# A change to a kernel

A Trainium2 kernel in raw Bass. Each change is traced through the code before it is run; then its result is given, and at the end why.

## The inputs

From the reference program:

~~~python
D_MODEL = 1024
BATCH = 1
SEQ = 512
DEPTH = 1
CHUNK = 64
Q_BLOCK = 128
FOX_HEADS = D_MODEL // 128
FOX_HD = 64
FOX_W = FOX_HEADS * FOX_HD
ML_HEADS = 4
ML_HD = D_MODEL // 8
ML_W = ML_HEADS * ML_HD
CONV_K = 4
N_MEM = 256
X_HEADS = 4
X_HD = D_MODEL // X_HEADS
D_FF = 4 * D_MODEL
N_BRANCH = 2
EPS = 1e-6
SPLIT_SIZES = (FOX_W, FOX_W, FOX_W, FOX_HEADS,
               2 * ML_W, ML_W, ML_W, ML_HEADS, ML_HEADS,
               N_BRANCH * D_MODEL)
IN_WIDTH = sum(SPLIT_SIZES)
SPLIT_POINTS = tuple(int(s) for s in np.cumsum(SPLIT_SIZES)[:-1])
kernel_name = "hybrid_fox_mlstm_gated_trunk"
_drawn_inputs = setup_inputs
def setup_inputs(seed: int = 0) -> dict:
    key = jax.random.key(seed)
    ks = jax.random.split(key, 32)
    f32 = jnp.float32
    def nrm(k, shape, fan_in):
        return jax.random.normal(k, shape, f32) * (fan_in ** -0.5)
    def gain(k, shape):
        return 1.0 + 0.02 * jax.random.normal(k, shape, f32)
    return {
        "x": jax.random.normal(ks[0], (BATCH, SEQ, D_MODEL), f32),
        "mem": jax.random.normal(ks[1], (BATCH, N_MEM, D_MODEL), f32),
        "norm_mix": gain(ks[2], (DEPTH, D_MODEL)),
        "norm_xattn": gain(ks[3], (DEPTH, D_MODEL)),
        "norm_mem": gain(ks[4], (DEPTH, D_MODEL)),
        "norm_mlp": gain(ks[5], (DEPTH, D_MODEL)),
        "w_in": nrm(ks[6], (DEPTH, D_MODEL, IN_WIDTH), D_MODEL),
        "b_fox_f": jax.random.uniform(ks[7], (DEPTH, FOX_HEADS), f32, 2.0, 5.0),
        "b_mlstm_i": 0.1 * jax.random.normal(ks[8], (DEPTH, ML_HEADS), f32),
        "b_mlstm_f": jax.random.uniform(ks[9], (DEPTH, ML_HEADS), f32, 3.0, 6.0),
        "b_gate": 0.01 * jax.random.normal(ks[10], (DEPTH, N_BRANCH * D_MODEL), f32),
        "conv_w": nrm(ks[11], (DEPTH, CONV_K, 2 * ML_W), CONV_K),
        "conv_b": 0.01 * jax.random.normal(ks[12], (DEPTH, 2 * ML_W), f32),
        "mlstm_norm": gain(ks[13], (DEPTH, ML_W)),
        "w_up_fox": nrm(ks[14], (DEPTH, FOX_W, D_MODEL), FOX_W),
        "w_up_mlstm": nrm(ks[15], (DEPTH, ML_W, D_MODEL), ML_W),
        "w_mix_out": nrm(ks[16], (DEPTH, D_MODEL, D_MODEL), D_MODEL),
        "w_xq": nrm(ks[17], (DEPTH, D_MODEL, D_MODEL), D_MODEL),
        "w_xkv": nrm(ks[18], (DEPTH, D_MODEL, 2 * D_MODEL), D_MODEL),
        "w_xo": nrm(ks[19], (DEPTH, D_MODEL, D_MODEL), D_MODEL),
        "w_mlp_in": nrm(ks[20], (DEPTH, D_MODEL, D_FF), D_MODEL),
        "w_mlp_out": nrm(ks[21], (DEPTH, D_FF, D_MODEL), D_FF),
        "norm_final": gain(ks[22], (D_MODEL,)),
    }
def setup_inputs(seed=0):
    import zlib
    import numpy as np
    out = dict(_drawn_inputs(seed))
    spreads = {}
    factors = {'norm_mix': 4.647,
     'norm_xattn': 8.0,
     'norm_mem': 8.0,
     'norm_mlp': 9.179,
     'b_mlstm_i': 64.0,
     'b_gate': 8.0,
     'conv_b': 24.327,
     'mlstm_norm': 8.0,
     'norm_final': 22.46}
    for name, (base, spread) in spreads.items():
        noise = np.random.default_rng([zlib.crc32(name.encode()), seed]).standard_normal(out[name].shape)
        drawn = base * np.exp(spread * noise) if base else spread * noise
        out[name] = __import__('jax').numpy.asarray(drawn.astype(out[name].dtype))
    for name, factor in factors.items():
        out[name] = (out[name] * factor).astype(out[name].dtype)
    return out
~~~

## The kernel

This version passes the check below. Parts that the changes do not touch are left out, as marked.

~~~python
from contextlib import ExitStack
import concourse.bass as bass
from concourse import mybir
F32 = mybir.dt.float32
F32R = mybir.dt.float32r
BF16 = mybir.dt.bfloat16
I32 = mybir.dt.int32
ALU = mybir.AluOpType
ACT = mybir.ActivationFunctionType
AX_X = mybir.AxisListType.X
P = 128
TOK = 512
NT = TOK // P
DM = 1024
KT = DM // P
FF = 4 * DM
MEM = 256
FOX_HEADS, FOX_HD = 8, 64
ML_HEADS, ML_HD = 4, 128
X_HEADS, X_HD = 4, 256
HALF_W = 512
CONV_K = 4
EPS = 1e-6
SEED = float(0x5F3759DF - 2 ** 30 - 2 ** 22)
HIDE = -1e30
C_FQ, C_FK, C_FV, C_FF = 0, 512, 1024, 1536
C_MQ, C_MK, C_MV, C_MO, C_MI, C_GF, C_GM = 1544, 2056, 2568, 3080, 3592, 3600, 4624
RING = 12
EDGE = 256
LOT = 4
STAGES = 3
WARM_UP = (6, 9)
LAST = FF // DM - 1
PRODUCTS = 7
SUM_OF = ((0, 0), (1, 1), (0, 1), (0, 1), (1, 1), (0, 0), (1, 0))
CHAIN = (0, 1, 0, 1, 0, 2, 0)
READ_BEFORE = {2: 0, 3: 1, 4: 2, 6: 4}
ADDED_BEFORE = {3: 2, 4: 1, 5: 0, 0: 5, 1: 4, 2: 3, 6: 6}
LAST_TILES = (0, 2, 1, 3)
PRODUCT = ((0, 0), (1, 0), (2, 0), (4, 2), (3, 1), (5, 3), (6, 0))
SUMMED = {1: (1, 0), 4: (2, 1), 2: (2, 0), 6: (3, 0)}
PAIRS = FOX_HEADS // 2
N_FOX = PAIRS * NT
N_ML = ML_HEADS * NT
N_X = X_HEADS * NT
X0 = N_ML
DECAY_TILES = [(i, j) for i in range(NT) for j in range(i)] + [(i, i) for i in range(NT)]
KB = 1024
ALIGN = 512
# ... lines 50 to 84 left out
UNITS = make_units()
UNIT = {u[0]: n for n, u in enumerate(UNITS)}
# ... lines 87 to 110 left out
HALVES = make_halves()
HALF_AT = {h[:3]: i for i, h in enumerate(HALVES)}
FIRST_HALF = {h[0]: i for i, h in reversed(list(enumerate(HALVES)))}
def group_end(n, j):
    return HALF_AT[(n, j, UNITS[n][3] // 4 - 1)] + 1
def kind(n):
    return UNITS[n][0].rstrip("0123456789")
def order(n):
    return int(UNITS[n][0][len(kind(n)):] or 0)
def by_tokens(n):
    return kind(n) in ("fox_v", "ml_v", "mix", "mem_v", "x_out")
def in_products(n):
    return UNITS[n][3] > KT
def unit_of(slab):
    return max(i for i in range(len(UNITS)) if SLAB0[i] <= slab)
def make_lots():
    lots, of_pair, freed, sum_no = [], {}, {}, {}
    buf, sums = 1, 0
# ... lines 129 to 156 left out
LOTS, LOT_OF, FREED, SUM_NO = make_lots()
LOADS = [sum(1 for x in LOTS[:i + 1] if x[3] == LOTS[i][3]) for i in range(len(LOTS))]
def free_after(pair):
    s = 2 * pair + 1 - RING
    if s < 0:
        return -1
    n = max(i for i in range(len(UNITS)) if SLAB0[i] <= s)
    return HALF_AT[(n, UNITS[n][5] - 1, (s - SLAB0[n]) // 4)]
def take_first(n, j):
    return kind(n) in ("up_fox", "up_ml") or UNITS[n][0] == "mem_v0" and j == 1
def make_steps():
    steps = []
    at = {}
    def before(h, *what):
        at.setdefault(h, ([], []))[0].extend(what)
    def after(h, *what):
        at.setdefault(h, ([], []))[1].extend(what)
    def first(name):
        return FIRST_HALF[UNIT[name]]
# ... lines 176 to 273 left out
    def second(p):
        n = unit_of(2 * p)
        return ((2 * p - SLAB0[n]) // 4 if kind(n).startswith("mlp") else p // 2) % 2 == 1
# ... lines 277 to 317 left out
    for step, n in steps:
# ... lines 319 to 322 left out
def trunk(nc, x, mem, norm_mix, norm_xattn, norm_mem, norm_mlp, w_in, b_fox_f, b_mlstm_i, b_mlstm_f,
# ... lines 324 to 328 left out
    with ExitStack() as ctx:
        def sem(name):
            return ctx.enter_context(nc.semaphore(name))
        def sb(name, shape, dt=F32):
            return ctx.enter_context(nc.sbuf_tensor(name, shape, dt))
# ... lines 334 to 370 left out
        def at(name, kb, shape, dt=F32):
            return nc.alloc_sbuf_tensor_at(name, shape, dt, offset=a0 + int(kb * KB))
# ... lines 373 to 377 left out
        A1 = 96
# ... lines 379 to 400 left out
        minus1 = at("minus1", 87.5, [P, P])
        ones = at("ones", 88, [P, P])
        forget = at("forget", 88.5, [P, NT + 2, 32])
        enter = at("enter", 89.5, [P, NT, 32])
        x_tok = at("x_tok", 24, [P, NT, DM])
        scaled = at("scaled", 72, [P, 2, DM])
        row_a = at("row_a", 80, [P, DM])
        row_b = at("row_b", 92, [P, DM])
        act2_hi, act2_lo = at("act2_hi", 0, [P, KT, TOK], F32R), at("act2_lo", 16, [P, KT, TOK], F32R)
        mem_k = at("mem_k", 32, [P, KT, MEM])
        h_tok = at("h_tok", 40, [P, NT, DM])
        mem_hi, mem_lo = at("mem_hi", 56, [P, KT, MEM], F32R), at("mem_lo", 64, [P, KT, MEM], F32R)
        mem_v = at("mem_v", 84, [P, MEM // P, DM])
        mem_tok = at("mem_tok", 86.5, [P, MEM // P, DM])
        x_prob = at("x_prob", 72, [P, 2, MEM])
        x_q = at("x_q", A1, [P, KT, TOK])
        x_prob_t = at("x_prob_t", A1 + 16, [P, X_HEADS, MEM // P, TOK])
        ff = at("ff", 56, [P, KT, TOK])
        ff_lo = at("ff_lo", 56, [P, KT, TOK], F32R)
        sa_hi, sb_hi = at("sa_hi", 32, [P, 4, TOK], F32R), at("sb_hi", 84, [P, 4, TOK // 2], F32R)
        square = at("square", A1, [P, 2, DM])
        mix_square = at("mix_square", 0, [P, HALF_W])
        result = at("result", A1 + 8, [P, 2, DM])
        two = [ctx.enter_context(nc.psum_tensor(f"bank{2 * i}", [P, 2, 512], F32)) for i in range(4)]
        bank = [two[i // 2][:, i % 2, :] for i in range(8)]
        s_xt = [sem(f"s_x{i}") for i in range(NT)]
        s_small = sem("s_small")
        s_const = sem("s_const")
        s_mem = sem("s_mem")
# ... lines 430 to 443 left out
        s_nhigh, s_nlow = sem("s_nhigh"), sem("s_nlow")
        s_w16 = sem("s_w16")
        s_grows, s_gturn = sem("s_grows"), sem("s_gturn")
        s_gate = sem("s_gate")
        s_gabs, s_gexp, s_gln, s_forget = sem("s_gabs"), sem("s_gexp"), sem("s_gln"), sem("s_forget")
        s_late = sem("s_late")
        s_rows, s_dhigh, s_dlow, s_sums = sem("s_rows"), sem("s_dhigh"), sem("s_dlow"), sem("s_sums")
        s_qhigh = sem("s_qhigh")
        s_fscore, s_fpeak, s_fexp, s_fprob = sem("s_fscore"), sem("s_fpeak"), sem("s_fexp"), sem("s_fprob")
        s_fturn, s_fpt, s_fvalue = sem("s_fturn"), sem("s_fpt"), sem("s_fvalue")
        s_score, s_peak, s_exp, s_prob = sem("s_score"), sem("s_peak"), sem("s_exp"), sem("s_prob")
        s_pturn, s_pt, s_value = sem("s_pturn"), sem("s_pt"), sem("s_value")
        s_yfh, s_yfl = sem("s_yfh"), sem("s_yfl")
        s_emt, s_hm = sem("s_emt"), sem("s_hm")
        s_numer = sem("s_numer")
        s_mturn, s_mgate, s_ymh, s_yml = sem("s_mturn"), sem("s_mgate"), sem("s_ymh"), sem("s_yml")
        s_conv_u = sem("s_conv_u")
        s_acc, s_tanh, s_silu = sem("s_acc"), sem("s_tanh"), sem("s_silu")
        s_merged, s_merh, s_merl = sem("s_merged"), sem("s_merh"), sem("s_merl")
        s_xv, s_oh, s_ol = sem("s_xv"), sem("s_oh"), sem("s_ol")
        s_relu2, s_ah, s_al = sem("s_relu2"), sem("s_ah"), sem("s_al")
        s_asum, s_sh, s_sl = sem("s_asum"), sem("s_sh"), sem("s_sl")
        s_edge, s_second_sum = sem("s_edge"), sem("s_second_sum")
        s_first_sum, s_root = sem("s_first_sum"), sem("s_root")
        s_eps, s_bias, s_seed = sem("s_eps"), sem("s_bias"), sem("s_seed")
# ... lines 469 to 474 left out
        def taken(eng, g):
            eng.wait_ge(s_taken[g % 2], g // 2 + 1)
        def group_done(eng, g):
            n = max(i for i in range(len(UNITS)) if GROUP0[i] <= g)
            eng.wait_ge(s_half, group_end(n, g - GROUP0[n]))
        def unit_done(eng, name):
            n = UNIT[name]
            eng.wait_ge(s_half, group_end(n, UNITS[n][5] - 1))
        def task(t):
            h, i = t // NT, t % NT
            return h, i, P * (i + 1)
        def bank_of(g):
            j = g - GROUP0[UNIT["mlp_in0"]]
            return bank[6 + j % 2 if j in (2, 3) else g % 2]
        def stage_pair(pair):
            lot, e, _ = LOT_OF[pair]
            return stage[LOTS[lot][3]][:, 2 * e:2 * e + 2, :]
        def lot_landed(eng, lot):
            eng.wait_ge(s_lot[LOTS[lot][3]], 16 * LOADS[lot])
        def folds(r, q, m):
            if r == LAST and q >= PRODUCTS - 2:
                return 2 * PRODUCTS * r + 2 * (PRODUCTS - 2) + 2 * m + q - (PRODUCTS - 2) + 1
            return 2 * PRODUCTS * r + 2 * q + m + 1
        def x_bank(h, d):
            return bank[(6 if h < X_HEADS - 1 else 2) + d]
        def decay_at(i):
            return P * i * (i + 1) // 2
        def decay_tile(i, j):
            return decay[:, decay_at(i) + P * j:decay_at(i) + P * j + P]
        def decay_sums(i, j):
            r, q = (i, 0) if i == j else (j, i - 1 - j)
            return bank[2 if i == j else 3][32 * r:32 * r + rows, P * q:P * q + P]
        n_norm = 3 * NT + 2
        def last_sum(i):
            tile = LAST_TILES[i]
            return folds(LAST, 5 + tile // 2, tile % 2)
        def norm_source(n):
            if n < NT:
                return x_tok[:, n, :]
            if n < NT + 2:
                return mem_tok[:, n - NT, :]
            i = (n - NT - 2) % NT
            return h_tok[:, LAST_TILES[i] if n >= n_norm else i, :]
        def norm_columns(n):
            return (slice(HALF_W, DM), slice(0, HALF_W)) if n >= n_norm else (slice(0, HALF_W), slice(HALF_W, DM))
        def by_square_root(n):
            return n < NT or n >= 2 * NT + 2
        def seeds(n):
            return n + 1 if n < NT else n - NT - 1
        def norm_gains(n):
            return ((row_a, s_row_a, 1), (row_b, s_row_b, 1), (row_a, s_row_a, 2),
                    (row_b, s_row_b, 2))[0 if n < NT + 2 else 1 + (n - NT - 2) // NT]
        def gain_of(pair, d):
            n = unit_of(2 * pair)
            if UNITS[n][1] != "w_in":
                return None
            c = 2 * pair + d - SLAB0[n]
            return gain_col[:, c:c + 1]
        def norm_target(n, b):
            ks = slice(4 * b, 4 * b + 4)
            if n < NT:
                return act1_hi[:, ks, P * n:P * n + P], act1_lo[:, ks, P * n:P * n + P]
            if n < NT + 2:
                i = n - NT
                return mem_hi[:, ks, P * i:P * i + P], mem_lo[:, ks, P * i:P * i + P]
            i = (n - NT - 2) % NT
            if n < 2 * NT + 2:
                return act2_hi[:, ks, P * i:P * i + P], act2_lo[:, ks, P * i:P * i + P]
            return act1_hi[:, ks, P * i:P * i + P], act1_lo[:, ks, P * i:P * i + P]
        @block.sync
        def _(sp):
            def load_x(i):
                sp.dma_start(x_tok[:, i, :], x[P * i:P * i + P, :]).then_inc(s_xt[i], 16)
            load_x(0)
            held = {}
            for lot, (n, c, half, buf) in enumerate(LOTS):
                _, w, row0, nk, col0, _ = UNITS[n]
                if half is None:
                    src = weights[w][row0 + LOT * P * c:row0 + LOT * P * (c + 1), col0:col0 + HALF_W]\
                        .rearrange("(k p) n -> p k n", p=P)
                else:
                    src = weights[w][row0:row0 + DM, HALF_W * half:HALF_W * (half + 1)]\
                        .rearrange("(u two p) n -> two p u n", two=2, p=P)[c]
                if buf in held:
                    what, count = FREED[held[buf]]
                    sp.wait_ge(s_low if what == "low" else s_wsum, count)
                elif buf == STAGES:
                    sp.wait_ge(s_nturn, 2 * n_norm)
                held[buf] = lot
                if lot < 2:
                    sp.dma_start(stage[buf][:, 0:2, :], src[:, 0:2, :]).then_inc(s_first[lot], 16)
                    sp.dma_start(stage[buf][:, 2:4, :], src[:, 2:4, :]).then_inc(s_lot[buf], 16)
                else:
                    sp.dma_start(stage[buf][:], src).then_inc(s_lot[buf], 16)
                if lot == 0:
                    load_x(1)
                if lot == 1:
                    load_x(2)
                    load_x(3)
                    row = 0
                    for v in (conv_w.rearrange("j (c p) -> (j c) p", p=P), conv_b.rearrange("(c p) -> c p", p=P),
                              b_gate.rearrange("(c p) -> c p", p=P), mlstm_norm.rearrange("(c p) -> c p", p=P)):
                        sp.dma_start(param_rows[row:row + v.shape[0], :], v).then_inc(s_param, 16)
                        row += v.shape[0]
            for i in range(NT):
                for s, c in zip(s_result, (slice(0, HALF_W), slice(HALF_W, DM))):
                    sp.wait_ge(s, i + 1)
                    tile = LAST_TILES[i]
                    sp.dma_start(out[P * tile:P * tile + P, c], result[:, i % 2, c]).then_inc(s_out[i % 2], 16)
            for s in s_out:
                sp.wait_ge(s, 16 * NT)
        @block.gpsimd
        def _(pool):
            n = 0
            def fill(ins):
                nonlocal n
                ins.then_inc(s_const, 1)
                n += 1
# ... lines 593 to 627 left out
            def small(dst, src):
                nonlocal n_small
                with nc.allow_non_contiguous_dma(reason="small parameters"):
                    pool.dma_start(dst, src, allow_slow_non_contiguous=True).then_inc(s_small, 16)
                n_small += 1
# ... lines 633 to 639 left out
            assert n_small == N_SMALL
            pool.wait_ge(s_value, X0)
            pool.wait_ge(s_hm, ML_HEADS)
            pool.dma_start(h_tok[:], x.rearrange("(i p) n -> p i n", p=P)).then_inc(s_residual, 16)
# ... lines 644 to 646 left out
            def load_row(row, gains, s):
                pool.dma_start(row[:], gains.partition_broadcast(P)).then_inc(s, 16)
# ... lines 649 to 664 left out
        def _(act):
            def copy(dst, src, **k):
                return act.activation(dst, src, ACT.Copy, **k)
            def high_weights(pair):
# ... lines 669 to 678 left out
                if gain_of(pair, 0) is None:
                    copy(w_hi[:, r:r + 2, :], stage_pair(pair)).then_inc(s_high, 1)
                    return
                if pair == 0:
# ... lines 683 to 686 left out
            def take(g):
# ... lines 688 to 695 left out
                elif k == "fox_k":
                    copy(fk_hi[:, j, :], b[:]).then_inc(s_qhigh, 1)
                elif k == "fox_v":
                    copy(fox_v[:, j, :], b[:]).then_inc(free, 1)
                elif k == "ml_v":
                    copy(ml_v[:, j, :], b[:]).then_inc(free, 1)
                elif k in ("conv_q", "conv_k"):
                    c = j + (4 if k == "conv_k" else 0)
                    if c == 0:
                        act.wait_ge(s_const, N_CONST)
                    if c >= 2:
                        act.wait_ge(s_acc, c - 1)
                    copy(conv_u[:, c % 2, 3:3 + TOK], b[:]).then_inc(s_conv_u, 1)
                    if c >= 2:
                        act.wait_ge(s_silu, c - 1)
                    act.wait_ge(s_prep, 1)
                    act.activation(conv_acc[:, c % 2, :], b[:], ACT.Identity, scale=conv_taps[:, c, 3:4],
                                   bias=conv_bias[:, c:c + 1]).then_inc(free, 1)
                elif k == "ml_o":
                    act.activation(ml_th[:, j, :], b[:], ACT.Tanh, scale=0.5).then_inc(free, 1)
                elif k in ("gate_fox", "gate_ml"):
                    t = 4 * order(n) + j
                    dst = gate_f[:, t, :] if k == "gate_fox" else gate_m[:, j, :]
                    if k == "gate_ml" and order(n) == 1:
                        act.wait_ge(s_merged, 4)
                    if k == "gate_ml" and order(n) == 0:
                        act.wait_ge(s_silu, 2 * 4)
                    col = t + (KT if k == "gate_ml" else 0)
                    act.wait_ge(s_prep, 1)
                    act.activation(dst, b[:], ACT.Tanh, scale=0.5, bias=gate_bias[:, col:col + 1]).then_inc(free, 1)
                elif k == "mem_k":
                    copy(mem_k[:, 4 * order(n) + j, :], b[:, 0:MEM]).then_inc(free, 1)
                elif k == "x_q":
                    act.activation(x_q[:, 4 * order(n) + j, :], b[:], ACT.Copy, scale=X_HD ** -0.5).then_inc(free, 1)
                elif k == "mem_v":
                    copy(mem_v[:, j, HALF_W * order(n):HALF_W * (order(n) + 1)], b[:]).then_inc(free, 1)
                elif k == "mlp_in":
                    a = 4 * order(n) + j
                    t = a % KT
                    act.activation(ff[:, t, :], b[:], ACT.Relu).then_inc(free, 1)
                    taken(act, g)
                    act.activation(ff[:, t, :], ff[:, t, :], ACT.Square).then_inc(s_relu2, 1)
                    act.wait_ge(s_relu2, a + 1)
                    toks = slice(0, TOK // 2 if t % 2 == 0 else TOK)
                    copy(act2_hi[:, t, toks], ff[:, t, toks]).then_inc(s_ah, 1)
            def norm(n):
                if n < NT:
                    act.wait_ge(s_xt[n], 16)
# ... lines 744 to 763 left out
            def root_seed(n):
                st, i = stat[:, n % 2, :], (n - NT - 2) % NT
                if n < NT:
                    act.wait_ge(s_eps, 1)
                else:
                    act.wait_ge(s_bias, n - 2 * NT - 1 + n // (4 * NT + 1))
                act.wait_ge(s_squares, n + 1)
                act.activation(st[:, 5:6], st[:, 0:1], ACT.Sqrt, scale=1.0 / DM,
                               bias=eps[:] if n < NT else first_bias[:, i:i + 1]).then_inc(s_seed, 1)
            def norm_first(n):
# ... lines 774 to 781 left out
                if stage_no == 1:
                    act.wait_ge(s_score, X0 + N_X)
                elif stage_no == 2:
                    unit_done(act, f"mlp_in{2 * LAST + 1}")
# ... lines 786 to 790 left out
            def norm_second(n):
                act.wait_ge(s_edge, 1)
                c = slice(0, EDGE)
                act.activation(square[:, 0, c], norm_source(n)[:, c], ACT.Square, accum_out=second_sum[:])\
                    .then_inc(s_second_sum, 1)
            def result_half(n):
                act.wait_ge(s_root, n - n_norm + 1)
                act.wait_ge(s_weighed, n - n_norm + 1)
                c = norm_columns(n)[0]
                act.activation(result[:, n % 2, c], norm_source(n)[:, c], ACT.Copy,
                               scale=stat[:, n % 2, 2:3]).then_inc(s_result[1], 1)
# ... lines 802 to 804 left out
            for step, n in steps:
# ... lines 806 to 826 left out
                elif step == "act_sums":
                    u = n % 4
                    act.wait_ge(s_asum, 3 * n + 1)
                    copy(act2_hi[:, 2 * u, TOK // 2:TOK], ff[:, 2 * u + 1, TOK // 2:TOK]).then_inc(s_sh, 1)
                    act.wait_ge(s_asum, 3 * n + 2)
                    copy(sa_hi[:, u, :], ff[:, 2 * u, :]).then_inc(s_sh, 1)
                    act.wait_ge(s_asum, 3 * n + 3)
                    copy(sb_hi[:, u, :], ff[:, 2 * u + 1, 0:TOK // 2]).then_inc(s_sh, 1)
                elif step == "conv_tanh":
                    act.wait_ge(s_acc, n + 1)
                    act.activation(conv_th[:, n % 2, :], conv_acc[:, n % 2, :], ACT.Tanh).then_inc(s_tanh, 1)
                elif step == "gate_rows":
                    act.wait_ge(s_gate, 1)
                    copy(gate_rows[:], bank[6][0:48, :]).then_inc(s_grows, 1)
                elif step == "gate_turn":
                    act.wait_ge(s_gabs, 1)
# ... lines 843 to 845 left out
                elif step == "decay":
                    for i, j in DECAY_TILES:
                        if i == j:
                            act.wait_ge(s_rows, 2)
                        else:
                            act.wait_ge(s_late, 2)
                        copy(decay_tile(i, j)[0:rows, :], decay_sums(i, j)).then_inc(s_dhigh, 1)
                elif step == "pair_exp":
                    keys = P * (n % NT + 1)
# ... lines 855 to 861 left out
                elif step == "pair_turned":
                    keys = P * (n % NT + 1)
                    act.wait_ge(s_fturn, n + 1)
                    if n >= 1:
                        act.wait_ge(s_fvalue, n)
                    copy(prob_t[:, :, 0:keys], two[2][:, :, 0:keys]).then_inc(s_fpt, 1)
                elif step == "probs" and n < X0:
                    _, _, keys = task(n)
# ... lines 870 to 915 left out
        def _(dve):
            links = [0]
            def link(ins):
                links[0] += 1
                ins.then_inc(s_chain, 1)
                dve.wait_ge(s_chain, links[0])
            def inverse_root(dst, half, tmp):
                link(dve.tensor_scalar(dst.bitcast(I32), half.bitcast(I32), -0.5, SEED, ALU.mult, ALU.add))
                for trip in range(3):
                    if dst.shape[1] == 1:
                        link(dve.scalar_tensor_tensor(tmp, dst, half, dst, ALU.mult, ALU.mult))
                    else:
                        link(dve.tensor_tensor(tmp, dst, dst, ALU.mult))
                        link(dve.tensor_tensor(tmp, tmp, half, ALU.mult))
                    link(dve.scalar_tensor_tensor(dst, tmp, 1.5, dst, ALU.add, ALU.mult))
            def root_of(n, dst, half, tmp, done=None):
                dve.wait_ge(s_seed, seeds(n))
                link(dve.reciprocal(dst, stat[:, n % 2, 5:6]))
                link(dve.scalar_tensor_tensor(tmp, dst, half, dst, ALU.mult, ALU.mult))
                ins = dve.scalar_tensor_tensor(dst, tmp, 1.5, dst, ALU.add, ALU.mult)
                if done:
                    ins.then_inc(s_root, 1)
                    dve.wait_ge(s_root, done)
                else:
                    link(ins)
            def half_mean_square(half, squares, width):
                link(dve.tensor_scalar(half, squares, -0.5 / width, -0.5 * EPS, ALU.mult, ALU.add))
            def low_weights(pair):
                dve.wait_ge(s_high, pair + 1)
                r = (2 * pair) % RING
                if gain_of(pair, 0) is None:
                    dve.tensor_tensor(w_lo[:, r:r + 2, :], stage_pair(pair), w_hi[:, r:r + 2, :].bitcast(F32),
                                      ALU.subtract).then_inc(s_low, 1)
                    return
                for d in range(2):
                    ins = dve.scalar_tensor_tensor(w_lo[:, r + d, :], stage_pair(pair)[:, d, :], gain_of(pair, d),
                                                   w_hi[:, r + d, :].bitcast(F32), ALU.mult, ALU.subtract)
                ins.then_inc(s_low, 1)
            def weight_sum(pair):
# ... lines 955 to 965 left out
                dve.tensor_tensor(dst, stage[LOTS[plus][3]][:, rows, :], stage[LOTS[minus][3]][:, rows, :],
                                  ALU.subtract).then_inc(s_wsum, 1)
            def quarter(h, c):
                return h_tok[:, 2 * h:2 * h + 2, HALF_W * c:HALF_W * (c + 1)]
# ... lines 970 to 993 left out
            def act_sums(v):
# ... lines 995 to 1000 left out
                dve.wait_ge(s_asum, 3 * v + 1)
                dve.tensor_tensor(a11, a22, a11, ALU.subtract).then_inc(s_asum, 1)
                dve.wait_ge(s_asum, 3 * v + 2)
                dve.tensor_tensor(a12, a12, a11, ALU.subtract).then_inc(s_asum, 1)
                dve.wait_ge(s_sh, 3 * v + 1)
                dve.tensor_tensor(ff_lo[:, 2 * u + 1, half:TOK], a22, act2_hi[:, 2 * u, half:TOK].bitcast(F32),
                                  ALU.subtract).then_inc(s_sl, 1)
                dve.wait_ge(s_asum, 3 * v + 3)
                dve.wait_ge(s_sh, 3 * v + 2)
                dve.tensor_tensor(ff_lo[:, 2 * u, :], ff[:, 2 * u, :], sa_hi[:, u, :].bitcast(F32), ALU.subtract)                   .then_inc(s_sl, 1)
                dve.wait_ge(s_sh, 3 * v + 3)
                dve.tensor_tensor(ff_lo[:, 2 * u + 1, 0:half], a12, sb_hi[:, u, :].bitcast(F32), ALU.subtract)                   .then_inc(s_sl, 1)
            def take(g):
                n = max(i for i in range(len(UNITS)) if GROUP0[i] <= g)
                j, k, b = g - GROUP0[n], kind(n), bank_of(g)
                free = s_taken[g % 2]
                if k == "fox_q":
                    dve.wait_ge(s_qhigh, j + 1)
                    dve.scalar_tensor_tensor(fq_lo[:, j, :], b[:], FOX_HD ** -0.5, fq_hi[:, j, :].bitcast(F32),
                                             ALU.mult, ALU.subtract).then_inc(free, 1)
                elif k == "fox_k":
                    dve.wait_ge(s_qhigh, PAIRS + j + 1)
                    dve.tensor_tensor(fk_lo[:, j, :], b[:], fk_hi[:, j, :].bitcast(F32), ALU.subtract)\
                       .then_inc(free, 1)
                elif k in ("conv_q", "conv_k"):
                    c = j + (4 if k == "conv_k" else 0)
# ... lines 1027 to 1034 left out
                elif k == "up_fox":
# ... lines 1036 to 1038 left out
                    dve.scalar_tensor_tensor(gate_f[:, t, :], gate_f[:, t, :], 1.0, b[:], ALU.add, ALU.mult)\
                       .then_inc(free, 1)
                elif k == "up_ml":
                    group_done(dve, g)
                    t = 4 * order(n) + j
                    taken(dve, GROUP0[UNIT[f"gate_ml{order(n)}"]] + j)
                    dve.scalar_tensor_tensor(gate_m[:, j, :], gate_m[:, j, :], 1.0, b[:], ALU.add, ALU.mult)\
                       .then_inc(free, 1)
                    taken(dve, g)
                    taken(dve, GROUP0[UNIT[f"up_fox{order(n)}"]] + j)
                    dve.tensor_tensor(gate_f[:, t, :], gate_f[:, t, :], gate_m[:, j, :], ALU.add)\
                       .then_inc(s_merged, 1)
                elif k in ("mix", "x_out"):
                    group_done(dve, g)
                    c = order(n)
                    if k == "mix":
                        dve.wait_ge(s_residual, 16)
                    else:
                        taken(dve, GROUP0[UNIT[f"mix{c}"]] + j)
                    dst = h_tok[:, j, HALF_W * c:HALF_W * (c + 1)]
                    dve.tensor_tensor(dst, b[:], dst, ALU.add).then_inc(free, 1)
                elif k == "mlp_in":
                    a = 4 * order(n) + j
                    t = a % KT
                    toks = slice(0, TOK // 2 if t % 2 == 0 else TOK)
                    dve.wait_ge(s_ah, a + 1)
                    dve.tensor_tensor(act2_lo[:, t, toks], ff[:, t, toks], act2_hi[:, t, toks].bitcast(F32),
                                      ALU.subtract).then_inc(s_al, 1)
            def silu(c):
                dst = ml_q[:, c, :] if c < 4 else ml_k[:, c - 4, :]
                dve.wait_ge(s_tanh, c + 1)
                dve.scalar_tensor_tensor(dst, conv_th[:, c % 2, :], 1.0, conv_acc[:, c % 2, :], ALU.add, ALU.mult)\
                   .then_inc(s_silu, 1)
# ... lines 1072 to 1084 left out
            def first_root_bias(i):
                dve.tensor_scalar(first_bias[:, i:i + 1], first_mean[:, i:i + 1], -2.0, None, ALU.mult)\
                   .then_inc(s_bias, 1)
            def norm_first(n):
                i = (n - NT - 2) % NT
                dve.wait_ge(s_first_sum, n - NT - 1)
                half_mean_square(first_mean[:, i:i + 1], first_sum[:, i:i + 1], DM)
                if by_square_root(n):
                    first_root_bias(i)
            def norm_second(n):
                i = NT - 1
                dve.wait_ge(s_second_sum, 1)
                link(dve.scalar_tensor_tensor(first_mean[:, i:i + 1], second_sum[:], -0.5 / DM, first_mean[:, i:i + 1],
                                              ALU.mult, ALU.add))
                first_root_bias(i)
# ... lines 1100 to 1116 left out
            for step, n in steps:
# ... lines 1118 to 1135 left out
                elif step == "norm_split":
                    for b in range(2):
                        hi, lo = norm_target(n, b)
                        dve.wait_ge(s_nhigh, 2 * n + b + 1)
                        src = bank[2 + 2 * (n % 2) + b][:].rearrange("p (k t) -> p k t", k=4)
                        dve.tensor_tensor(lo, src, hi.bitcast(F32), ALU.subtract).then_inc(s_nlow, 1)
                elif step == "parameters":
                    dve.wait_ge(s_pturned, 1)
# ... lines 1144 to 1148 left out
                    link(dve.tensor_copy(w16_hi, w16[:]))
                    dve.tensor_tensor(w16_lo, w16[:], w16_hi.bitcast(F32), ALU.subtract).then_inc(s_w16, 1)
                elif step == "conv_silu":
                    silu(n)
# ... lines 1153 to 1164 left out
                elif step == "decay":
# ... lines 1166 to 1171 left out
                    for i, j in DECAY_TILES:
                        dve.wait_ge(s_dhigh, len(DECAY_TILES) - (NT if i > j else 0))
                        dve.tensor_tensor(decay_tile(i, j)[32:32 + rows, :], decay_sums(i, j),
                                          decay_tile(i, j)[0:rows, :].bitcast(F32), ALU.subtract).then_inc(s_dlow, 1)
                    dve.wait_ge(s_dlow, len(DECAY_TILES))
                    dve.tensor_copy(decay[64:P, :], decay[0:64, :].bitcast(F32)).then_inc(s_dlow, 1)
# ... lines 1178 to 1202 left out
                elif step == "probs":
                    h, i, keys = task(n)
                    i2, row = n % 2, FOX_HEADS + task(n)[0]
                    dve.wait_ge(s_score, n + 1)
                    link(dve.tensor_reduce(ml_m[:, i2, 0:1], bank[2 + i2][:, 0:keys], AX_X, ALU.max))
                    link(dve.scalar_tensor_tensor(ml_top[:, h, i:i + 1], ml_m[:, i2, 0:1], c_tile[:, i, row:row + 1],
                                                  c_all[:, i, row:row + 1], ALU.add, ALU.max))
                    dve.tensor_tensor(ml_m[:, i2, 1:2], c_tile[:, i, row:row + 1], ml_top[:, h, i:i + 1],
                                      ALU.subtract).then_inc(s_peak, 1)
                    dve.wait_ge(s_exp, n + 1)
                    if n >= 2:
                        dve.wait_ge(s_pturn, n - 1)
                    dve.tensor_tensor_reduce(prob[:, i2, 0:keys], bank[5][:, 0:keys], dwt[:, 0:keys],
                                             ML_HD ** -0.5, 0.0, ALU.mult, ALU.add,
                                             ml_den[:, h, i:i + 1]).then_inc(s_prob, 1)
                elif step == "fox_split":
                    dve.wait_ge(s_yfh, n + 1)
                    dve.tensor_tensor(yf_lo[:, n, :], bank[6 + n % 2][:], yf_hi[:, n, :].bitcast(F32), ALU.subtract)\
                       .then_inc(s_yfl, 1)
                elif step == "ml_quotient":
                    num = bank[6 + n % 2][:].rearrange("p (i e) -> p i e", i=NT)
                    dve.wait_ge(s_prob, NT * (n + 1))
                    dve.wait_ge(s_emt, n + 1)
                    link(dve.scalar_tensor_tensor(ml_stat[:, 1, :], ml_den[:, n, :], -1.0, ml_den[:, n, :],
                                                  ALU.mult, ALU.max))
                    link(dve.tensor_tensor(ml_stat[:, 2, :], ml_stat[:, 1, :], ml_stat[:, 0, :], ALU.max))
                    link(dve.reciprocal(ml_stat[:, 3, :], ml_stat[:, 2, :]))
                    dve.wait_ge(s_value, NT * (n + 1))
# ... lines 1231 to 1245 left out
                elif step == "ml_split":
# ... lines 1247 to 1250 left out
                    dve.scalar_tensor_tensor(ym_lo[:, n, :], ml_h2[:], ml_gain[:, n:n + 1],
                                             ym_hi[:, n, :].bitcast(F32), ALU.mult, ALU.subtract).then_inc(s_yml, 1)
                elif step == "merge_split":
                    dve.wait_ge(s_merh, n + 1)
                    dve.scalar_tensor_tensor(act1_lo[:, n, :], gate_f[:, n, :], 0.5, act1_hi[:, n, :].bitcast(F32),
                                             ALU.mult, ALU.subtract).then_inc(s_merl, 1)
                elif step == "x_split":
                    for d in range(2):
                        dve.wait_ge(s_oh, 2 * n + d + 1)
                        dve.tensor_tensor(act2_lo[:, 2 * n + d, :], x_bank(n, d)[:],
                                          act2_hi[:, 2 * n + d, :].bitcast(F32), ALU.subtract).then_inc(s_ol, 1)
        @block.tensor
        def _(pe):
# ... lines 1264 to 1346 left out
            def norm_turn(n):
                if n == 0:
                    pe.wait_ge(s_const, N_IDENT)
                if n >= 2:
                    pe.wait_ge(s_nlow, 2 * (n - 1))
                for b in range(2):
                    pe.wait_ge(s_scaled, 2 * n + b + 1)
                    for q in range(4):
                        k = 4 * b + q
                        ins = pe.transpose(bank[2 + 2 * (n % 2) + b][:, P * q:P * q + P],
                                           scaled[:, n % 2, P * k:P * k + P], ident[:])
                    ins.then_inc(s_nturn, 1)
# ... lines 1359 to 1407 left out
            def pair_turn(t):
                i = t % NT
                pe.wait_ge(s_fprob, 2 * (t + 1))
                if t >= 1:
                    pe.wait_ge(s_fpt, t)
                for d in range(2):
                    for j in range(i + 1):
                        ins = pe.transpose(bank[4 + d][:, P * j:P * j + P], (prob, prob_b)[t % 2][:, d, P * j:P * j + P],
                                           ident[:])
                ins.then_inc(s_fturn, 1)
# ... lines 1418 to 1448 left out
            def x_scores(t):
                h, i = (t - X0) // NT, t % NT
                if i == 0:
                    n = UNIT[f"x_q{h // 2}"]
                    taken(pe, GROUP0[n] + 2 * (h % 2) + 1)
                    taken(pe, GROUP0[n] + 2 * (h % 2))
                    pe.wait_ge(s_nlow, 2 * (2 * NT + 2))
                pe.wait_ge(s_exp, t - 1)
                for d in range(2):
                    ins = pe.matmul(bank[2 + t % 2][:, 0:MEM], x_q[:, 2 * h + d, P * i:P * i + P],
                                    mem_k[:, 2 * h + d, :], start=(d == 0), stop=(d == 1))
                ins.then_inc(s_score, 1)
            def turn(t):
                pe.wait_ge(s_prob, t + 1)
                if t < X0:
                    keys, src, dst = task(t)[2], prob[:, t % 2, :], bank[4]
                    if t >= 1:
                        pe.wait_ge(s_pt, t)
                else:
                    keys, src, dst = MEM, x_prob[:, t % 2, :], bank[4 + t % 2]
                    pe.wait_ge(s_pt, t - 1)
                for j in range(keys // P):
                    ins = pe.transpose(dst[:, P * j:P * j + P], src[:, P * j:P * j + P], ident[:])
                ins.then_inc(s_pturn, 1)
            def values(t):
                h, i, _ = task(t)
                pe.wait_ge(s_pt, t + 1)
                if h < 2:
                    pe.wait_ge(s_yfl, 3 + h)
                else:
                    pe.wait_ge(s_mgate, h - 1)
                taken(pe, GROUP0[UNIT["ml_v"] + 1] - 1)
                taken(pe, GROUP0[UNIT["ml_v"] + 1] - 2)
                for j in range(i + 1):
                    ins = pe.matmul(bank[6 + h % 2][:, P * i:P * i + P], prob_t[:, t % 2, P * j:P * j + P],
                                    ml_v[:, j, ML_HD * h:ML_HD * (h + 1)], start=(j == 0), stop=(j == i))
                ins.then_inc(s_value, 1)
            def ml_turn(h):
                pe.wait_ge(s_hm, h + 1)
                for i in range(NT):
                    ins = pe.transpose(bank[6 + h % 2][:, P * i:P * i + P], ml_h[:, P * i:P * i + P], ident[:])
                ins.then_inc(s_mturn, 1)
            def x_values(h):
                pe.wait_ge(s_pt, X0 + NT * (h + 1))
                n = UNIT[f"mem_v{h // 2}"]
                taken(pe, GROUP0[n] + 1)
                taken(pe, GROUP0[n])
                if 0 < h < X_HEADS - 1:
                    pe.wait_ge(s_ol, 2 * h)
                if h == X_HEADS - 1:
                    pe.wait_ge(s_exp, X0 + N_X)
                for d in range(2):
                    col = X_HD * h + P * d
                    for j in range(MEM // P):
                        ins = pe.matmul(x_bank(h, d)[:], mem_v[:, j, col:col + P], x_prob_t[:, h, j, :],
                                        start=(j == 0), stop=(j == 1))
                    ins.then_inc(s_xv, 1)
            pe.wait_ge(s_const, 1)
            for _ in range(WARM_UP[0]):
                pe.matmul(bank[7][:, 0:P], ones[:], ones[:], start=True, stop=True)
            pe.wait_ge(s_gains, 16)
            pe.wait_ge(s_const, N_IDENT)
            pe.transpose(bank[4][:, 0:KT], gain_rows[:], ident[0:KT, 0:KT]).then_inc(s_gains_turned, 1)
            for _ in range(WARM_UP[1]):
                pe.matmul(bank[7][:, 0:P], ones[:], ones[:], start=True, stop=True)
            for step, n in steps:
                if step == "half":
                    product(n) if in_products(HALVES[n][0]) else half(n)
# ... lines 1517 to 1548 left out
N_SMALL = 6
N_CONST = 23
N_IDENT = 3
_INS = ["x", "mem", "norm_mix", "norm_xattn", "norm_mem", "norm_mlp", "w_in", "b_fox_f", "b_mlstm_i",
        "b_mlstm_f", "b_gate", "conv_w", "conv_b", "mlstm_norm", "w_up_fox", "w_up_mlstm", "w_mix_out",
        "w_xq", "w_xkv", "w_xo", "w_mlp_in", "w_mlp_out", "norm_final"]
def kernel(**inputs):
# ... lines 1556 to 1560 left out
    for name in _INS:
# ... lines 1562 to 1565 left out
        args.append(nc.dram_tensor(f"in_{name}", a.shape, F32, kind="ExternalInput").ap())
    args.append(nc.dram_tensor("out_0", (TOK, DM), F32, kind="ExternalOutput").ap())
# ... lines 1568 to 1571 left out
~~~

## The check

Each version is built for the chip and then run in the instruction-level simulator with its race detector on. The run must end, and the outputs must be finite and agree with the reference within bounds. A version can fail by a data race, a semaphore race, a deadlock, NaN or inf, wrong values, a read of memory that it has not written, or a refusal by the build. The simulator fills memory that was never written with NaN and refuses most reads of bytes that still belong to an earlier tile.

## Change 1, to the kernel above

~~~diff
--- before.py
+++ after.py
@@ -410,11 +410,13 @@
         mem_k = at("mem_k", 32, [P, KT, MEM])
         h_tok = at("h_tok", 40, [P, NT, DM])
         mem_hi, mem_lo = at("mem_hi", 56, [P, KT, MEM], F32R), at("mem_lo", 64, [P, KT, MEM], F32R)
-        mem_v = at("mem_v", 84, [P, MEM // P, DM])
+        mem_v = at("mem_v", 84, [P, MEM // P, DM], F32R)
+        mem_v_lo = at("mem_v_lo", -57, [P, MEM // P, DM], F32R)
         mem_tok = at("mem_tok", 86.5, [P, MEM // P, DM])
         x_prob = at("x_prob", 72, [P, 2, MEM])
         x_q = at("x_q", A1, [P, KT, TOK])
-        x_prob_t = at("x_prob_t", A1 + 16, [P, X_HEADS, MEM // P, TOK])
+        x_prob_t = at("x_prob_t", A1 + 16, [P, X_HEADS, MEM // P, TOK], F32R)
+        x_prob_lo = at("x_prob_lo", A1, [P, X_HEADS, MEM // P, TOK], F32R)
         ff = at("ff", 56, [P, KT, TOK])
         ff_lo = at("ff_lo", 56, [P, KT, TOK], F32R)
         sa_hi, sb_hi = at("sa_hi", 32, [P, 4, TOK], F32R), at("sb_hi", 84, [P, 4, TOK // 2], F32R)
@@ -453,6 +455,7 @@
         s_fturn, s_fpt, s_fvalue = sem("s_fturn"), sem("s_fpt"), sem("s_fvalue")
         s_score, s_peak, s_exp, s_prob = sem("s_score"), sem("s_peak"), sem("s_exp"), sem("s_prob")
         s_pturn, s_pt, s_value = sem("s_pturn"), sem("s_pt"), sem("s_value")
+        s_pt_low, s_vhigh = sem("s_pt_low"), sem("s_vhigh")
         s_yfh, s_yfl = sem("s_yfh"), sem("s_yfl")
         s_emt, s_hm = sem("s_emt"), sem("s_hm")
         s_numer = sem("s_numer")
@@ -558,6 +561,8 @@
                 if buf in held:
                     what, count = FREED[held[buf]]
                     sp.wait_ge(s_low if what == "low" else s_wsum, count)
+                elif buf == 2:
+                    sp.wait_ge(s_xv, 2 * X_HEADS)
                 elif buf == STAGES:
                     sp.wait_ge(s_nturn, 2 * n_norm)
                 held[buf] = lot
@@ -728,7 +733,7 @@
                 elif k == "x_q":
                     act.activation(x_q[:, 4 * order(n) + j, :], b[:], ACT.Copy, scale=X_HD ** -0.5).then_inc(free, 1)
                 elif k == "mem_v":
-                    copy(mem_v[:, j, HALF_W * order(n):HALF_W * (order(n) + 1)], b[:]).then_inc(free, 1)
+                    copy(mem_v[:, j, HALF_W * order(n):HALF_W * (order(n) + 1)], b[:]).then_inc(s_vhigh, 1)
                 elif k == "mlp_in":
                     a = 4 * order(n) + j
                     t = a % KT
@@ -1048,6 +1053,11 @@
                     taken(dve, GROUP0[UNIT[f"up_fox{order(n)}"]] + j)
                     dve.tensor_tensor(gate_f[:, t, :], gate_f[:, t, :], gate_m[:, j, :], ALU.add)\
                        .then_inc(s_merged, 1)
+                elif k == "mem_v":
+                    c = slice(HALF_W * order(n), HALF_W * (order(n) + 1))
+                    dve.wait_ge(s_vhigh, MEM // P * order(n) + j + 1)
+                    dve.tensor_tensor(mem_v_lo[:, j, c], b[:], mem_v[:, j, c].bitcast(F32), ALU.subtract)\
+                       .then_inc(free, 1)
                 elif k in ("mix", "x_out"):
                     group_done(dve, g)
                     c = order(n)
@@ -1215,6 +1225,13 @@
                     dve.tensor_tensor_reduce(prob[:, i2, 0:keys], bank[5][:, 0:keys], dwt[:, 0:keys],
                                              ML_HD ** -0.5, 0.0, ALU.mult, ALU.add,
                                              ml_den[:, h, i:i + 1]).then_inc(s_prob, 1)
+                elif step == "turned" and n >= X0:
+                    t = n - X0
+                    h, tok = t // NT, slice(P * (n % NT), P * (n % NT) + P)
+                    dve.wait_ge(s_pt, n + 1)
+                    dve.tensor_tensor(x_prob_lo[:, h, :, tok],
+                                      bank[4 + n % 2][:, 0:MEM].rearrange("p (k t) -> p k t", k=2),
+                                      x_prob_t[:, h, :, tok].bitcast(F32), ALU.subtract).then_inc(s_pt_low, 1)
                 elif step == "fox_split":
                     dve.wait_ge(s_yfh, n + 1)
                     dve.tensor_tensor(yf_lo[:, n, :], bank[6 + n % 2][:], yf_hi[:, n, :].bitcast(F32), ALU.subtract)\
@@ -1467,6 +1484,8 @@
                 else:
                     keys, src, dst = MEM, x_prob[:, t % 2, :], bank[4 + t % 2]
                     pe.wait_ge(s_pt, t - 1)
+                    if t >= X0 + 2:
+                        pe.wait_ge(s_pt_low, t - X0 - 1)
                 for j in range(keys // P):
                     ins = pe.transpose(dst[:, P * j:P * j + P], src[:, P * j:P * j + P], ident[:])
                 ins.then_inc(s_pturn, 1)
@@ -1489,7 +1508,7 @@
                     ins = pe.transpose(bank[6 + h % 2][:, P * i:P * i + P], ml_h[:, P * i:P * i + P], ident[:])
                 ins.then_inc(s_mturn, 1)
             def x_values(h):
-                pe.wait_ge(s_pt, X0 + NT * (h + 1))
+                pe.wait_ge(s_pt_low, NT * (h + 1))
                 n = UNIT[f"mem_v{h // 2}"]
                 taken(pe, GROUP0[n] + 1)
                 taken(pe, GROUP0[n])
@@ -1500,8 +1519,11 @@
                 for d in range(2):
                     col = X_HD * h + P * d
                     for j in range(MEM // P):
-                        ins = pe.matmul(x_bank(h, d)[:], mem_v[:, j, col:col + P], x_prob_t[:, h, j, :],
-                                        start=(j == 0), stop=(j == 1))
+                        v, v_lo = (m[:, j, col:col + P] for m in (mem_v, mem_v_lo))
+                        p, p_lo = (m[:, h, j, :] for m in (x_prob_t, x_prob_lo))
+                        for q, (still, moving) in enumerate(((v, p), (v, p_lo), (v_lo, p))):
+                            ins = pe.matmul(x_bank(h, d)[:], still, moving, start=(j == 0 and q == 0),
+                                            stop=(j == 1 and q == 2))
                     ins.then_inc(s_xv, 1)
             pe.wait_ge(s_const, 1)
             for _ in range(WARM_UP[0]):
~~~

### Trace

**Step 1. The diff, hunk by hunk.**
- Memory map: `mem_v` and `x_prob_t` become F32R. `mem_v_lo` is new at a0−57 KiB (2·1024·4 B = 8 KiB). `x_prob_lo` is new at A1, 4·2·512·4 B = 16 KiB, over `x_q`.
- Semaphores `s_pt_low` and `s_vhigh` are new.
- SP: the first lot in buffer 2 waits `s_xv` >= 8.
- ACT `take`, `mem_v`: the copy raises `s_vhigh` instead of `free`.
- DVE `take`, `mem_v`: a new subtraction into `mem_v_lo` raises `free`.
- DVE: a new "turned" branch for n >= X0 writes `x_prob_lo` from bank 4 + n%2 and raises `s_pt_low`.
- PE `turn`: an extra wait on `s_pt_low`.
- PE `x_values`: waits `s_pt_low`, and issues three F32R products per j.

**Step 2. Does `x_prob_lo` overwrite `x_q` too soon?** `x_q[:, 2*h + d, P*i:P*i+P]` lies at A1 + 2048·(2h+d) + 512·i bytes. `x_prob_lo[:, h, k, tok]` lies at A1 + 4096·h + 2048·k + 512·i. These are the same bytes for the same task.
- n=16 (h=0, i=0): scores read 0..511 and 2048..2559, and the subtraction writes exactly these.
- n=25 (h=2, i=1): both use 8192+512 and 10240+512.
- n=31 (h=3, i=3): both use 12288+1536 and 14336+1536.

So a subtraction can only destroy queries that its own task has read. Its `dve.wait_ge(s_pt, n + 1)` follows the turned copy, which needs `turn(n)`. That waits `s_prob`, which for this task can only follow its scores. PE matmuls also finish in program order, as the Trainium skill's TensorE page states. Heads 2 and 3 of `x_q` may be written by ACT later, but at 8 KiB and up, disjoint from heads 0 and 1.

**Step 3. Who uses A1 later?** `square` (96 to 104 KiB) and `result` (104 to 112) are among the tensors that share it. The printed guard for stage 1 is `act.wait_ge(s_score, X0 + N_X)`, which covered `x_q` only. Could ACT write at A1 while `x_values` still reads `x_prob_lo`? Stage 1 normalizes `h_tok` after x_out has been added. A whole x_out group contracts all 1024 columns of `act2`, so it needs head 3's output. The DVE `x_split` and the `s_oh` copies, taken from `x_bank`, come after PE's `s_xv`. `norm_first` is partly left out, but its data come from that sum, so the old wait was not the only ordering. This closes by the data chain.

**Step 4. Banks 4 and 5.** `turn(t)` fills 256 columns, two 128-wide transposes; `rearrange("p (k t) -> p k t", k=2)` gives [128, 2, 128], the shape of the destination. ACT and DVE both read the bank, which collides if simultaneous. DVE waits `s_pt` n+1, after the copy.
- t=16, 17: no extra wait, and no earlier x task in those banks.
- t=18: `s_pt_low` >= 1, the subtraction of t=16, same bank 4.
- t=24: >= 7, that of t=22.
- t=31: >= 14, that of t=29, bank 5.

The next writers after t=31 are norm transposes; PE has by then passed `x_values(3)`, which waits `s_pt_low` 16. Both banks are drained.

**Step 5. `x_values` and its counts.** h=0 waits 4, h=1 waits 8, h=3 waits 16; one increment per task gives 16 in all. DVE has seen `s_pt` before each increment, so ACT's `x_prob_t` writes are ordered too. Flags: `start` only at j=0, q=0; `stop` only at j=1, q=2; six matmuls accumulate in one bank. Operands are [128,128] stationary and [128,512] moving, all F32R; the sum is v·p + v·p_lo + v_lo·p, dropping only the product of two remainders.

**Step 6. `mem_v_lo` writes and `s_taken`.** `MEM // P * order(n) + j + 1` gives 1, 2, 3, 4 for (0,0), (0,1), (1,0), (1,1), and ACT raises `s_vhigh` once per take. These four cover both rows and both column halves, so no byte is read unwritten. Does `s_taken` get two increments or none? ACT dropped its `free`, DVE adds one: exactly one per group. `x_values` waits `taken` for both groups, which now also implies ACT's `mem_v`. Whether DVE calls `take` for these groups is in left-out lines; its `take` already serves products alongside ACT.

**Step 7. Does DVE waiting on ACT hang?** All engines walk one `steps` list. DVE's take and "turned" wait for ACT work at the same step, and ACT waits PE's earlier work. No later step is awaited in the printed lines. An earlier DVE branch catching "turned" would starve `s_pt_low`, and lines 1178 to 1202 are left out; no printed line shows one.

**Step 8. Memory at −57 KiB and the SP wait.** A lot is [P, 4, 512] F32 = 8 KiB, the size of `mem_v_lo`. Two rings of 12·512·4 B make 48 KiB, so −57 to −49 fits a stage buffer just before them; the allocations are left out. The SP wait on buffer 2 indicates the alias. `s_xv` is raised twice per head, 8 in total, so the load starts after PE's last read.

Can the wait hang? It does if buffer 2 first appears before the x weights. `make_lots` is left out; `buf, sums = 1, 0` would suit alternation of 0 and 1 before products. If products first use buffer 2, their first pair has `free_after` at 2·pair+1−12, which with 16 x_out slabs directly before it lands at slab 5 of x_out0. That is its second half, already needing heads 2 and 3, so consumers ask for that lot only after `s_xv` has reached 8.

**Step 9. Legality.** Subtractions take one PSUM and one SBUF input, so at most one tensor from PSUM, and write SBUF. Start partitions agree. F32R remainders written by DVE already appear in `w_lo`. Two more semaphores are added to the list; the full count cannot be formed.

**Step 10. Weighing.** No fault is certain in the printed lines. The riskiest access is `mem_v_lo` in the stage area, closed for later loads by `sp.wait_ge(s_xv, 2 * X_HEADS)`; its address and the first use of buffer 2 remain unseen. Next is `x_prob_lo` over `x_q`, closed by `dve.wait_ge(s_pt, n + 1)`. A pass is the forecast, with a hang or a race over the stage area as the main remaining risk.

Verdict before the run: it passes the check (chance of passing: 77 in 100).

### Result

The version passed the check. It also gave the right result on a Trainium2 chip.

## Why change 1 passed

A near version failed with a data race:

~~~text
RaceCondition: Single-core race (core 0)
WRITE(stage2_51) without proper synchronization with prior op WRITE(mem_v_lo_101) which is DVE instruction #646, but this WRITE is only synchronized with DVE instructions through #645. The current op is SDMA packets on HWDGE queue of SP (qSPDynamicHW) engines 0,1,2,3,4,5,6,7,8,9,10,11,12,13,14,15 (#56 on engine 0).
Prior Instruction I-3305 : DVE TensorTensor wait:S[s_vhigh]>=4 out=[dt.float32r@mem_v_lo_101_set+1536:[[2048, 128], [1, 512]]] in=[dt.float32@bank0_set+512:[[1024, 128], [1, 512]], dt.float32@mem_v_100_set+1536:[[2048, 128], [1, 512]]] op=AluOpType.subtract  update:S[s_taken1]++1
[cut]
~~~

From that version to this one:

~~~diff
--- before.py
+++ after.py
@@ -562,4 +562,6 @@
                     what, count = FREED[held[buf]]
                     sp.wait_ge(s_low if what == "low" else s_wsum, count)
+                elif buf == 2:
+                    sp.wait_ge(s_xv, 2 * X_HEADS)
                 elif buf == STAGES:
                     sp.wait_ge(s_nturn, 2 * n_norm)
~~~

The riskiest place is `mem_v_lo`, put at −57 KiB over a weight-staging buffer. The near version's message names the overlap: a write of `stage2_51` by an SP DMA against DVE #646, which writes `mem_v_lo_101`. That instruction waits `s_vhigh` >= 4 and starts at element 1536, so it is the fourth subtraction (j=1, columns 512 on). SP was ordered with DVE only through #645.

The two versions differ only in `elif buf == 2: sp.wait_ge(s_xv, 2 * X_HEADS)`. A first load into a buffer has no entry in `held`, so no wait on `FREED` applies to it, and without this branch the first load into buffer 2 has no wait of its own.

With it, SP waits for 8, and `s_xv` is raised twice for each of four heads. `x_values(2)` and `x_values(3)` first wait `taken` for both groups of `mem_v1`; in the printed DVE lines that `free` increment comes from the subtraction into `mem_v_lo`. So 8 implies #646 is done. It also implies PE's reads of `mem_v_lo` are done: the increments sit on the matmuls, and the Trainium skill's TensorE page says matmuls complete in program order. The message names only the write; an overwrite of PE's reads in the near version is likely, not run by itself.

The rule, that a DMA load over bytes that compute engines have written or read needs a wait implying those accesses are complete, rests on the message and code.

The trace in hindsight. Step 8 decided it: the alias with buffer 2 and the `s_xv` wait of 8, four heads times two. Its recounted sizes hold: 8 KiB per lot, 48 KiB for two rings. Step 7 is false where it says "All engines walk one `steps` list": the printed SP block runs `for lot, (n, c, half, buf) in enumerate(LOTS)`, so it settles nothing about SP's new wait. Step 8 covers that wait, but its buffer order, slab layout and stage address were guesses about left-out lines. The message settles the alias, and the pass settles that the wait does not hang in the simulator; the chip run gave the right result. Steps 6 and 7 also leaned on unseen DVE dispatch lines, which the message partly settles: the `mem_v` subtraction is issued.

To carry over. When a change places a new tensor over a DMA staging buffer, check the buffer's first load, which has no earlier lot to wait for, and that its wait implies both the last write and the last read of the new tensor.
